# A change to a kernel

A Trainium2 kernel in Tile. Each change is traced through the code before it is run; then its result is given, and at the end why.

## The inputs

From the reference program:

~~~python
D_MODEL = 1024
BATCH = 1
SEQ = 512
DEPTH = 2
ATTN_WIDTH = D_MODEL // 2
HEAD_DIM = 64
N_ATTN_HEADS = ATTN_WIDTH // HEAD_DIM
CONV_WIDTH = D_MODEL - ATTN_WIDTH
CONV_K = 3
DILATED_BRANCHES = ((128, 1), (512, 4), (2048, 16))
BLOCK = 128
D_FF = 2816
N_SUB = 3
N_MOD = 3
IN_COLS = 3 * ATTN_WIDTH + 3 * CONV_WIDTH
EPS = 1e-6
NEG = -1e30
kernel_name = "hymba_dilated_attn_shortconv_macaron"
_drawn_inputs = setup_inputs
def setup_inputs(seed: int = 0) -> dict:
    key = jax.random.key(seed)
    ks = jax.random.split(key, 14)
    D = D_MODEL
    nrm = jax.random.normal
    return {
        "x": nrm(ks[0], (BATCH, SEQ, D), jnp.float32),
        "c": nrm(ks[1], (BATCH, D), jnp.float32),
        "w_ada": nrm(ks[2], (DEPTH, D, N_SUB * N_MOD * D), jnp.float32) * (0.5 * D ** -0.5),
        "b_ada": nrm(ks[3], (DEPTH, N_SUB * N_MOD * D), jnp.float32) * 0.02,
        "norm_g": 1.0 + 0.02 * nrm(ks[4], (DEPTH, N_SUB, D), jnp.float32),
        "w_in": nrm(ks[5], (DEPTH, D, IN_COLS), jnp.float32) * D ** -0.5,
        "q_norm_g": 1.0 + 0.02 * nrm(ks[6], (DEPTH, HEAD_DIM), jnp.float32),
        "k_norm_g": 1.0 + 0.02 * nrm(ks[7], (DEPTH, HEAD_DIM), jnp.float32),
        "conv_w": nrm(ks[8], (DEPTH, CONV_K, CONV_WIDTH), jnp.float32) * CONV_K ** -0.5,
        "conv_b": nrm(ks[9], (DEPTH, CONV_WIDTH), jnp.float32) * 0.02,
        "w_out": nrm(ks[10], (DEPTH, D, D), jnp.float32) * D ** -0.5,
        "ffn_w1": nrm(ks[11], (DEPTH, 2, D, 2 * D_FF), jnp.float32) * D ** -0.5,
        "ffn_w2": nrm(ks[12], (DEPTH, 2, D_FF, D), jnp.float32) * D_FF ** -0.5,
    }
def setup_inputs(seed=0):
    import zlib
    import numpy as np
    out = dict(_drawn_inputs(seed))
    spreads = {}
    factors = {'norm_g': 3.993, 'q_norm_g': 34.151, 'k_norm_g': 34.321, 'conv_b': 29.23}
    for name, (base, spread) in spreads.items():
        noise = np.random.default_rng([zlib.crc32(name.encode()), seed]).standard_normal(out[name].shape)
        drawn = base * np.exp(spread * noise) if base else spread * noise
        out[name] = __import__('jax').numpy.asarray(drawn.astype(out[name].dtype))
    for name, factor in factors.items():
        out[name] = (out[name] * factor).astype(out[name].dtype)
    return out
~~~

## The kernel

This version passes the check below.

~~~python
import math
from contextlib import ExitStack, nullcontext
import numpy as np
import concourse.bass as bass
import concourse.tile as tile
from concourse import mybir
from concourse._compat import with_exitstack
F32 = mybir.dt.float32
F32R = mybir.dt.float32r
BF16 = mybir.dt.bfloat16
I32 = mybir.dt.int32
AF = mybir.ActivationFunctionType
ALU = mybir.AluOpType
AX = mybir.AxisListType
D = 1024
S = 512
DEPTH = 2
KD = D // 128
HEADS = 8
HD = 64
DFF = 2816
NF = DFF // 128
EPS = 1e-6
NEG = -1e30
NP = NF // 2
PARTS = ((0, 4), (4, 4), (8, 3))
MIXER = (("heads", 0), ("heads", 1), ("conv", 0), ("heads", 2), ("heads", 3), ("conv", 1), ("conv", 2), ("conv", 3))
SUMMED = 1536
ROOTED = 2560
DRAINED = 3328
PACE = 768
LATER = 2048
EARLY = 128
AHEAD = 2
LOADED = 2
SUMS = 2
MOVING = {2: 0, 1: 1, 3: 2, 5: 3, 7: 4, 6: 5, 4: 6, 11: 1, 12: 0, 13: 1, 14: 0, 21: 6, 22: 2, 23: 6, 24: 2}
SPLIT = 3
HALVES = (slice(0, 256), slice(256, 512))
def _units(t):
    for l in range(DEPTH):
        for s in range(3):
            if s == 1:
                for kind, n in MIXER:
                    if kind == "heads":
                        for u in range(4):
                            yield ("qkv", l, n, u), t["w_qkv"][l, n, u], 768
                    else:
                        for c in (2, 1, 0):
                            yield ("gcu", l, n, c), t["w_gcu"][l, n, c], D
                for j in range(KD):
                    yield ("out", l, j), t["w_out"][l, j], D
                continue
            which = s // 2
            for group in _ffn_order():
                for u in group:
                    if u[0] == "part":
                        p = u[1]
                        for j in range(KD):
                            src = t["w2a"][l, which, p, j] if p < 2 else t["w2b"][l, which, j]
                            yield ("w2", l, which, p, j), src, 2 * PARTS[p][1] * 128
                    elif u[1] < 20:
                        yield ("w1", l, which, *u), t["w1"][l, which, u[0]], D
def _ffn_order():
    order = [[(0, 11), (0, 12)], [(0, 13), (0, 14)], [(0, 21), (0, 22)], [(0, 23), (0, 24)], [(1, 1), (1, 2)]]
    ends = [p0 + n - 1 for p0, n in PARTS]
    for n in range(1, NP - 2):
        order += [[(n, 5)], [(n, 6)]]
        if n - 1 in ends:
            order += [[("part", ends.index(n - 1))]]
        order += [[u] for u in ((n + 1, 1), (n, 7), (n + 1, 2), (n, 4), (n, 3))]
    n, m = NP - 2, NP - 1
    order += [[u] for u in ((n, 5), (n, 6), (m, 1), (n, 7), (m, 2), (m, 5), (m, 6), (n, 4), (m, 7), (n, 3), (m, 4),
                            (m, 3))]
    return order + [[("part", len(PARTS) - 1)]]
@with_exitstack
def trunk(ctx: ExitStack, tc: tile.TileContext, t: dict):
    nc = tc.nc
    PSUM = bass.MemoryType.PSUM
    base = ctx.enter_context(tc.tile_pool(name="base", bufs=1))
    wp = ctx.enter_context(tc.tile_pool(name="wp", bufs=1))
    tmp = ctx.enter_context(tc.tile_pool(name="tmp", bufs=1))
    psum = ctx.enter_context(tc.tile_pool(name="psum", bufs=1, space=PSUM))
    def acc_bank():
        return psum.tile([128, 512], F32, name="acc", tag="acc", bufs=6)
    def tp_bank(dt=F32):
        return psum.tile([128, 512], dt, name="tp", tag="tp", bufs=2)
    s_bank = acc_bank
    def half_kb(name):
        return tmp.tile([128, S], F32, name=name, tag="ev", bufs=8)
    def sums():
        return tmp.tile([128, S], F32, name="ssq", tag="ssq", bufs=1)
    cb = base.tile([128, D], F32, name="cb")
    x = [base.tile([128, S], F32, name=f"x{j}") for j in range(KD)]
    par = base.tile([128, t["par"].shape[1]], F32, name="par")
    b_ada = par[:, 0:144].rearrange("p (l s m j) -> p l s m j", l=DEPTH, s=3, m=3)
    norm_g = par[:, 144:192].rearrange("p (l s j) -> p l s j", l=DEPTH, s=3)
    conv_w = par[:, 192:216].rearrange("p (l j k) -> p l j k", l=DEPTH, j=4)
    conv_b = par[:, 216:224].rearrange("p (l j) -> p l j", l=DEPTH)
    ident = base.tile([128, 128], F32, name="ident")
    mask = base.tile([128, 512], F32, name="mask")
    identr = base.tile([128, 128], F32R, name="identr")
    ones = base.tile([128, 1], F32, name="ones")
    nc.vector.memset(ones, 1.0)
    row = base.tile([1, 128], F32, name="row")
    nc.vector.memset(row, 1.0)
    qkg = base.tile([128, DEPTH, 4, HD], F32, name="qkg")
    def late_constants():
        nc.sync.dma_start(mask, t["mask"])
        nc.sync.dma_start(qkg.rearrange("p l q h -> p (l q h)"), t["qkg"].to_broadcast([128, DEPTH * 4 * HD]))
        nc.vector.tensor_copy(identr, ident)
        for l in range(DEPTH):
            nc.vector.tensor_scalar(qkg[:, l, 0:2], qkg[:, l, 0:2], HD ** -0.5, None, op0=ALU.mult)
    def raw_tile():
        return wp.tile([128, 1024], F32, name="raw", tag="raw", bufs=5)
    def load(src, n=1024):
        raw = raw_tile()[:, :n]
        nc.sync.dma_start(raw, src)
        return raw
    def halves(key, raw, n=1024):
        pool, bufs = place.get(key, (wp, 4))
        hi = pool.tile([128, 1024], F32R, name="whi", tag="whi", bufs=bufs)[:, :n]
        lo = pool.tile([128, 1024], F32R, name="wlo", tag="wlo", bufs=bufs)[:, :n]
        nc.scalar.activation(hi, raw, AF.Copy)
        nc.vector.tensor_tensor(out=lo, in0=raw, in1=hi.bitcast(F32), op=ALU.subtract)
        return hi, lo
    order = list(_units(t))
    loaded, fetched = {}, []
    blocks = {}
    sum_pool = []
    def add_block(out, src):
        nc.gpsimd.dma_start(out, src, accum_op=ALU.add)
    def load_unit(key, src, n):
        if key[0] != "w1":
            return load(src, n)
        b11, b12, b21, b22 = (src[b] for b in range(4))
        pair, which = key[:4], key[4]
        if which > 10:
            return load(src[which - 11])
        b = blocks.setdefault(pair, {})
        if which == 1:
            b[11] = sum_pool[0].tile([128, 1024], F32, name="left", tag="left", bufs=3)
            nc.sync.dma_start(b[11], b11)
            return b[11]
        if which == 5:
            b["sum"] = sum_pool[0].tile([128, 1024], F32, name="sum", tag="sum", bufs=2)
            nc.sync.dma_start(b["sum"], b21)
            add_block(b["sum"], b22)
            return b["sum"]
        if which == 2:
            b[12] = load(b12)
            return b[12]
        return load(b22) if which == 4 else None
    def split_unit(key, raw, src, n):
        if key[0] != "w1" or key[4] > 10:
            return halves(key, raw, n)
        pair, which = key[:4], key[4]
        b = blocks[pair]
        if which == 6:
            raw = b.pop("sum")
        elif which == 7:
            raw = b.pop(11)
        elif which == 3:
            raw = blocks.pop(pair)[12]
        out = halves(key, raw)
        if which == 1:
            nc.scalar.activation(raw, raw, AF.Copy, scale=-1.0)
        elif which == 5:
            nc.vector.tensor_tensor(out=raw, in0=raw, in1=b[11], op=ALU.add)
            add_block(b[11], src[2])
        elif which == 6:
            nc.vector.tensor_tensor(out=b[12], in0=b[12], in1=raw, op=ALU.subtract)
        return out
    place = {}
    lead = [AHEAD, LOADED, SUMS]
    hold = [len(order)]
    def fetch(upto):
        for i in range(min(upto + lead[1] + lead[2], len(order))):
            key, src, n = order[i]
            if i not in loaded and (i < upto + lead[1] or key[0] == "w1" and key[4] == 5):
                loaded[i] = load_unit(key, src, n)
        for i in range(len(fetched), min(upto, hold[0])):
            key, src, n = order[i]
            fetched.append(split_unit(key, loaded[i], src, n))
            loaded[i] = None
    used = [0]
    def weights(*key):
        i = used[0]
        used[0] += 1
        assert order[i][0] == key, (order[i][0], key)
        fetch(i + 1 + lead[0])
        return fetched[i]
    steps = []
    def after(columns, step):
        steps.append([columns, step])
    def tick(columns):
        if steps:
            steps[0][0] -= columns
            while steps and steps[0][0] <= 0:
                over, step = steps.pop(0)
                step()
                if steps:
                    steps[0][0] += over
    def flush():
        while steps:
            steps.pop(0)[1]()
    def bulk(out, a, b, first, last):
        product(out, a, b, first, last)
        tick(out.shape[-1])
    def product(out, a, b, first, last):
        nc.tensor.matmul(out, a[0], b[0], start=first, stop=False)
        nc.tensor.matmul(out, a[0], b[1], start=False, stop=False)
        nc.tensor.matmul(out, a[1], b[0], start=False, stop=last)
    def shared_bulk(out, a, b, first):
        for i, (p, q) in enumerate(((a[0], b[0]), (a[0], b[1]), (a[1], b[0]))):
            nc.tensor.matmul(out, p, q, start=first and i == 0, stop=i == 2, skip_group_check=True)
        tick(out.shape[-1])
    mods = {}
    def mod_tile(l, s):
        raw = base.tile([128, 3, KD], F32, name=f"mod{l}{s}")
        fin = base.tile([128, 3, KD], F32, name=f"fin{l}{s}")
        mods[l, s] = raw, fin
        return raw, fin
    def ada_load(l, s, m, j):
        w = wp.tile([128, D], F32, name="ada", tag="ada", bufs=2)
        nc.sync.dma_start(w, t["w_ada"][l, (s * 3 + m) * KD + j])
        return w
    def ada_job(w, l, s, m, j):
        raw, _ = mods[l, s]
        nc.vector.scalar_tensor_tensor(w, w, 1.0, cb, op0=ALU.mult, op1=ALU.mult,
                                       accum_out=raw[:, m, j:j + 1])
    def ada_norm(l, s, j):
        raw, fin = mods[l, s]
        nc.vector.tensor_tensor(out=fin[:, 0:2, j], in0=raw[:, 0:2, j], in1=b_ada[:, l, s, 0:2, j], op=ALU.add)
        nc.vector.scalar_tensor_tensor(fin[:, 1, j], fin[:, 1, j], 1.0, norm_g[:, l, s, j],
                                       op0=ALU.add, op1=ALU.mult)
    def ada_gate(l, s):
        raw, fin = mods[l, s]
        nc.vector.tensor_tensor(out=fin[:, 2], in0=raw[:, 2], in1=b_ada[:, l, s, 2], op=ALU.add)
        if s != 1:
            nc.vector.tensor_scalar(fin[:, 2], fin[:, 2], 0.5, None, op0=ALU.mult)
    jobs = []
    ended = []
    ready = []
    def next_job(n=1):
        for _ in range(n):
            if jobs:
                fetch_job(2)
                f, args = jobs.pop(0)
                w = ready.pop(0)
                with tc.issue_after(ended[0].ins) if ended else nullcontext():
                    f(*w, *args)
    def fetch_job(n):
        for f, args in jobs[len(ready):n]:
            ready.append([ada_load(*args)] if f is ada_job else [])
    def later(l, s):
        def gate(l, s):
            for j in range(KD):
                jobs.append((ada_job, (l, s, 2, j)))
            jobs.append((ada_gate, (l, s)))
        def norm(l, s):
            mod_tile(l, s)
            for j in range(KD):
                for m in range(2):
                    jobs.append((ada_job, (l, s, m, j)))
            jobs.append((ada_norm, (l, s, slice(0, KD))))
        if s == 0:
            gate(l, 0 if l == 0 else 1)
            if l == 0:
                norm(l, 1)
                gate(l, 1)
            norm(l, 2)
            if l > 0:
                gate(l, 2)
        elif l + 1 < DEPTH:
            gate(l, 2)
            norm(l + 1, 0)
            gate(l + 1, 0)
            norm(l + 1, 1)
    def rsqrt(ss, n, inv):
        def small(dt=F32):
            return tmp.tile([128, 8], dt, name="sm", tag="sm", bufs=24)[:, :n]
        def product(p, q):
            o = small()
            nc.vector.tensor_tensor(out=o, in0=p, in1=q, op=ALU.mult)
            return o
        def line(p, k, c, dt=F32):
            o = small(dt)
            nc.vector.tensor_scalar(o, p, k, c, op0=ALU.mult, op1=ALU.add)
            return o
        def joined(p, c, q, op):
            o = small()
            nc.vector.scalar_tensor_tensor(o, p, c, q, op0=op, op1=ALU.mult)
            return o
        a = line(ss, inv, EPS)
        y = line(a.bitcast(I32), -0.5, float(0x5F1FFFF9), I32).bitcast(F32)
        k = 0.703952253
        y = joined(joined(product(y, y), -k, a, ALU.mult), k * 2.38924456, y, ALU.add)
        e = product(product(y, y), a)
        return joined(product(line(e, 0.375, -1.25), e), 1.875, y, ALU.add)
    def squares(acc, j, cols):
        if j == 0:
            nc.scalar.activation(acc[:, cols], x[j][:, cols], AF.Square)
            return
        sq = half_kb("sq")[:, :cols.stop - cols.start]
        nc.scalar.activation(sq, x[j][:, cols], AF.Square)
        nc.vector.tensor_tensor(out=acc[:, cols], in0=acc[:, cols], in1=sq, op=ALU.add)
    def inv_rms(acc, n):
        ss = tp_bank()
        for i in range(n):
            nc.tensor.matmul(ss[:, i:i + 1], acc[:, i * 128:(i + 1) * 128], ones, start=(i == 0), stop=(i == n - 1),
                             skip_group_check=True)
        return rsqrt(ss[:, 0:n], n, 1.0 / D)
    def spread(r, rb=None):
        n = r.shape[-1]
        rb = tp_bank() if rb is None else rb
        for i in range(n):
            nc.tensor.transpose(rb[:, i * 128:(i + 1) * 128], r[:, i:i + 1].to_broadcast([128, 128]), ident)
        return rb[:, :n * 128]
    def new_h():
        two = [base.tile([128, 14 * S], F32R, name="h", tag="h", bufs=2) for _ in range(2)]
        return [two[k // 2][:, k % 2 * 7 * S:(k % 2 + 1) * 7 * S] for k in range(KD // 2)] + two
    def plain(h):
        hh = [h[k // 2][:, k % 2 * 1024:k % 2 * 1024 + 512] for k in range(KD)]
        hl = [h[k // 2][:, k % 2 * 1024 + 512:k % 2 * 1024 + 1024] for k in range(KD)]
        return hh, hl
    def moving(h, k, which):
        o = MOVING[which] * 512
        return h[k][:, o:o + 256], h[k][:, o + 256:o + 512]
    def scaled(z, l, s, rb, cols, j):
        nc.vector.scalar_tensor_tensor(z, x[j][:, cols], mods[l, s][1][:, 1, j:j + 1], rb, op0=ALU.mult, op1=ALU.mult)
    def shifted(hi, lo, l, s, z, j):
        shift = mods[l, s][1][:, 0, j:j + 1]
        nc.scalar.activation(hi, z, AF.Identity, bias=shift)
        nc.vector.scalar_tensor_tensor(lo, z, shift, hi.bitcast(F32), op0=ALU.add, op1=ALU.subtract)
    def modulate(h, l, s, rb, cols, j):
        hh, hl = plain(h)
        z = half_kb("z")[:, :cols.stop - cols.start]
        scaled(z, l, s, rb, cols, j)
        shifted(hh[j][:, cols], hl[j][:, cols], l, s, z, j)
    class Blocks:
        def __init__(self, l, s, h, pool, first):
            self.l, self.s, self.h, self.pool = l, s, h, pool
            self.first = [v.rearrange("p (k i n) -> p k i n", k=2, i=2) for v in first]
            self.late = {}
            self.made = set()
        def shift(self, out, z, j):
            nc.scalar.activation(out, z, AF.Identity, bias=mods[self.l, self.s][1][:, 0, j:j + 1])
        def early(self, rb, k):
            z = half_kb("z").rearrange("p (i n) -> p i n", i=2)
            v = self.first[k // 2][:, k % 2]
            for i, j in enumerate((2 * k + 1, 2 * k)):
                scaled(z[:, i], self.l, self.s, rb, HALVES[0], j)
                self.shift(v[:, i], z[:, i], j)
            to = self.h[k][:, 0:1024].rearrange("p (c i n) -> p c i n", c=2, i=2)
            split(to[:, :, 0], to[:, :, 1], v)
        def put(self, two, which, v):
            o = MOVING[which] * 512
            to = self.h[KD // 2 + two].rearrange("p (k c) -> p k c", k=2)[:, :, o:o + 512]
            split(to[:, :, 0:256], to[:, :, 256:512], v)
        def combine(self, out, a, b):
            nc.vector.tensor_tensor(out=out, in0=a, in1=b, op=ALU.subtract)
        def second(self, rb, two):
            b12, b22 = [self.pool.tile([128, S], F32, name="tv", tag="tv", bufs=4)
                        .rearrange("p (k n) -> p k n", k=2) for _ in range(2)]
            for i, v in enumerate((b12, b22)):
                for k in range(2):
                    j = 4 * two + 2 * k + i
                    scaled(v[:, k], self.l, self.s, rb, HALVES[1], j)
                    self.shift(v[:, k], v[:, k], j)
                self.put(two, 21 + i, v)
            self.late[two] = b12, b22, half_kb("t").rearrange("p (k n) -> p k n", k=2)
            self.made.update((p, two) for p in (21, 22, 23, 24, 3))
        def t1(self, two):
            b12, b22, t = self.late[two]
            self.combine(t, b12, self.first[two][:, :, 1])
            self.put(two, 5, t)
            self.made.add((5, two))
        def t2(self, two):
            b12, b22, t = self.late[two]
            self.combine(t, b22, t)
            self.put(two, 6, t)
            self.made.add((6, two))
        def t3(self, two):
            b12, b22, t = self.late[two]
            self.combine(b12, b12, b22)
            self.put(two, 7, b12)
            self.made.add((7, two))
        def t4(self, two):
            b12, b22, t = self.late[two]
            self.combine(t, self.first[two][:, :, 0], t)
            self.put(two, 4, t)
            self.made.add((4, two))
    def split(hi, lo, v):
        nc.scalar.activation(hi, v, AF.Copy)
        return nc.vector.tensor_tensor(out=lo, in0=v, in1=hi.bitcast(F32), op=ALU.subtract)
    class Tail:
        blocks = []
        def __init__(self, l, s):
            self.l, self.s = l, s
            self.nl, self.ns = (l, s + 1) if s < 2 else (l + 1, 0)
            self.last = self.nl == DEPTH
            if not self.last:
                self.acc = sums()
        def add(self, j, ps, cols, done):
            gate = mods[self.l, self.s][1][:, 2, j:j + 1]
            nc.vector.scalar_tensor_tensor(x[j][:, cols], ps, gate, x[j][:, cols], op0=ALU.mult, op1=ALU.add)
            if done and self.last:
                nc.sync.dma_start(t["out"][j][:, cols], x[j][:, cols])
            elif done:
                squares(self.acc, j, cols)
        def run(self, ks, key, done, pool=None, side_by_side=0, late=None, then=None):
            ws = {}
            n = len(ks) + (late is not None)
            def products(ps, j, cols, which):
                for i in which:
                    a = [w[:, i * 128:(i + 1) * 128] for w in ws[j]]
                    bulk(ps, a, [v[:, cols] for v in ks[i]], i == 0, i == n - 1)
            def part(j, cols):
                ps = acc_bank()[:, :cols.stop - cols.start]
                products(ps, j, cols, range(n))
                self.add(j, ps, cols, done)
            full = KD - SPLIT if done else KD
            j0 = 0
            if side_by_side:
                banks = [acc_bank() for _ in range(2)]
                for j in range(2):
                    ws[j] = weights(*key, j)
                    products(banks[j], j, slice(0, S), range(n - side_by_side))
                if late:
                    ks.append(late())
                for j in range(2):
                    products(banks[j], j, slice(0, S), range(n - side_by_side, n))
                    self.add(j, banks[j], slice(0, S), done)
                if then:
                    then()
                j0 = 2
            for j in range(j0, full):
                if not done:
                    next_job()
                ws[j] = weights(*key, j)
                part(j, slice(0, S))
                if not done and j < KD - 1:
                    next_job()
            if full == KD:
                return None
            for j in range(full, KD):
                ws[j] = weights(*key, j)
            fetch(used[0] + (4 if key[0] == "out" else 4 - SPLIT))
            h = blocks = None
            if not self.last:
                h = new_h()
                blocks = Blocks(self.nl, self.ns, h, *pool()) if self.ns != 1 else None
            def norm(cols):
                r = []
                after(SUMMED, lambda: r.append(inv_rms(self.acc[:, cols], 2)))
                after(SUMMED if blocks and cols.start else ROOTED, lambda: r.append(spread(r[0])))
                return r
            def change(half, r):
                for j in range(KD):
                    after(EARLY, lambda j=j: modulate(h, self.nl, self.ns, r[1], HALVES[half], j))
            r = None
            for cols in HALVES:
                for j in range(full, KD):
                    part(j, cols)
                if self.last:
                    continue
                flush()
                r = norm(cols)
                if cols.start:
                    continue
                if blocks:
                    for k in range(KD // 2):
                        after(EARLY, lambda k=k, r=r: blocks.early(r[1], k))
                else:
                    change(0, r)
            if blocks:
                self.blocks[:] = [blocks]
                for two in range(2):
                    after(EARLY, lambda two=two: blocks.second(r[1], two))
                for step in (blocks.t1, blocks.t2, blocks.t3):
                    for two in range(2):
                        after(LATER, lambda step=step, two=two: step(two))
            elif not self.last:
                change(1, r)
            return h
    def evacuation(l, which, hid_pool):
        banks, sums_of = {}, {}
        hid = {}
        waiting = []
        def opened():
            while waiting:
                in_halves(*waiting.pop(0))
        def silu(v):
            nc.scalar.activation(v, v, AF.Silu)
        def added(n, i, bank):
            v = sums_of[n, i]
            nc.vector.tensor_tensor(out=v, in0=bank, in1=v, op=ALU.add)
            return v
        def copied(n, i):
            sums_of[n, i] = half_kb("ev")
            nc.scalar.activation(sums_of[n, i], banks[n, "a"], AF.Copy)
        def hidden(n, half, gate, up):
            v = half_kb("hid")
            nc.vector.tensor_tensor(out=v, in0=up, in1=gate, op=ALU.mult)
            if hid_pool:
                in_halves(n, half, v)
            else:
                waiting.append((n, half, v))
        def in_halves(n, half, v):
            if n not in hid:
                hp = hid_pool[0]
                hid[n] = [hp.tile([128, 2, S], F32R, name=m, tag=m, bufs=PARTS[0][1]) for m in ("hidh", "hidl")]
            a, b = [z[:, :, HALVES[half]] for z in hid[n]]
            ended[:] = [split(a, b, v.rearrange("p (f n) -> p f n", f=2))]
        def done(n, p):
            if p == 1:
                copied(n, 1)
            elif p == 2:
                silu(added(n, 1, banks.pop((n, "b"))))
            elif p == 6:
                copied(n, 2)
            elif p == 7:
                copied(n, 3)
                added(n, 3, banks[n, "c"])
            elif p == 4:
                hidden(n, 0, sums_of.pop((n, 1)), banks.pop((n, "a")))
            elif p == 3:
                gate = added(n, 2, banks.pop((n, "c")))
                silu(gate)
                hidden(n, 1, gate, sums_of.pop((n, 3)))
                sums_of.pop((n, 2))
            elif p in (12, 22):
                sums_of[n, p] = half_kb("ev")
                nc.scalar.activation(sums_of[n, p], banks.pop((n, BANKS[p])), AF.Silu)
            elif p in (14, 24):
                hidden(n, p // 20, sums_of.pop((n, p - 2)), banks.pop((n, BANKS[p])))
        return banks, done, hid, opened
    BANKS = {1: "a", 6: "a", 7: "a", 4: "a", 2: "b", 5: "c", 3: "c",
             11: 11, 12: 11, 13: 21, 14: 21, 21: 12, 22: 12, 23: 22, 24: 22}
    kept = {}
    class Feed:
        def __init__(self, l, which, h, group, banks):
            self.h, self.group, self.banks = h, group, banks
            self.opened = set()
            self.ws = []
            for n, p in group:
                if p == 11:
                    hold[0] = used[0] + 4
                self.ws.append(kept.pop(p) if p > 20 else weights("w1", l, which, n, p))
                if 10 < p < 20:
                    kept[p + 10] = self.ws[-1]
                if p in (1, 2, 5, 11, 13, 21, 23):
                    banks[n, BANKS[p]] = acc_bank()
                    self.opened.add((n, p))
        def step(self, k):
            for (n, p), w in zip(self.group, self.ws):
                while (2 < p < 10 or p > 20) and (p, k // 2) not in Tail.blocks[0].made:
                    steps.pop(0)[1]()
                for f in range(2):
                    o = (f * 4 + k) * 128
                    shared_bulk(self.banks[n, BANKS[p]][:, f * 256:f * 256 + 256], [v[:, o:o + 128] for v in w],
                                moving(self.h, k, p), (n, p) in self.opened and k == f == 0)
    def feed(l, which, h, group, banks, done):
        f = Feed(l, which, h, group, banks)
        for k in range(KD // 2):
            f.step(k)
        for n, p in group:
            done(n, p)
        if group[-1][1] > 20:
            release(group[-1][1] == 24)
    def release(last):
        if last:
            hold[0] = len(order)
            for two in range(2):
                after(LATER, lambda two=two: Tail.blocks[0].t4(two))
        else:
            hold[0] += 2
        fetch(used[0] + (AHEAD if last else 2))
    def ffn(l, s, h, carried, groups=()):
        which = s // 2
        tail = Tail(l, s)
        later(l, s)
        pool = []
        banks, done, hid, opened = evacuation(l, which, pool)
        todo = _ffn_order()
        if groups:
            todo = todo[groups[1]:]
            groups[0](banks, done)
        while todo[0][0] != (1, 4):
            feed(l, which, h, todo.pop(0), banks, done)
        flush()
        carried.close()
        stack = ExitStack()
        pool.append(stack.enter_context(tc.tile_pool(name="hid", bufs=1)))
        opened()
        for at, group in enumerate(todo):
            if group[0][0] != "part":
                feed(l, which, h, group, banks, done)
                if group[0][1] in (7, 3):
                    left = len(jobs) - (2 * KD - 1) * sum(g[0][0] == "part" and g[0][1] < len(PARTS) - 1 for g in todo[at:])
                    places = sum(g[0][1] in (7, 3) for g in todo[at:])
                    next_job(max(0, -(-left // places)))
                continue
            p = group[0][1]
            p0, np = PARTS[p]
            ks = [[z[:, f] for z in hid[n]] for n in range(p0, p0 + np) for f in range(2)]
            def room():
                hp = pool[0]
                return (stack.enter_context(tc.tile_pool(name="next", bufs=1)),
                        [hp.tile([128, D], F32, name="hva", tag=m, bufs=PARTS[0][1]) for m in ("hidh", "hidl")])
            out = tail.run(ks, ("w2", l, which, p), p == len(PARTS) - 1, room, 2 if p == len(PARTS) - 1 else 0)
        assert not jobs, len(jobs)
        return out, stack
    def mixer(l, s, h):
        hh, hl = plain(h)
        spare = [z[:, 4 * S:] for z in h[:KD // 2]]
        turns = {"v": 0, "abb": 0}
        def spare_part(name, n):
            i = turns[name]
            turns[name] = (i + 1) % (12 if name == "v" else 6)
            per = 3 * S // n
            return spare[i // per + (0 if name == "v" else 2)][:, i % per * n:i % per * n + n]
        tail = Tail(l, s)
        mix = ExitStack()
        mp = mix.enter_context(tc.tile_pool(name="mix", bufs=1))
        finished = set()
        y = {}
        def project(g):
            ws = [weights("qkv", l, g, u) for u in range(4)]
            qk, v = [], []
            for pair in ((0, 1), (2, 3)):
                if g == 0 and pair[0]:
                    flush()
                banks = [acc_bank()[:, :384] for _ in pair]
                for k in range(KD):
                    o = (k % 2) * 384
                    for b, ps in zip(pair, banks):
                        tb = slice(b * 128, (b + 1) * 128)
                        bulk(ps, (hh[k][:, tb], hl[k][:, tb]), [w[:, o:o + 384] for w in ws[k // 2]],
                             k == 0, k == KD - 1)
                ss = tmp.tile([128, 8], F32, name="sm", tag="sm", bufs=24)
                raw = []
                for i, ps in enumerate(banks):
                    sq = mp.tile([128, 256], F32, name="qq", tag="qq", bufs=2)
                    nc.scalar.activation(sq, ps[:, 0:256], AF.Square)
                    nc.vector.reduce_sum(ss[:, 4 * i:4 * i + 4], sq.rearrange("p (a h) -> p a h", h=HD), axis=AX.X)
                    vt = spare_part("v", 256).rearrange("p (i m h) -> p i m h", i=2, m=2)
                    split(vt[:, :, 0], vt[:, :, 1], ps[:, 256:384].rearrange("p (i h) -> p i h", h=HD))
                    v.append(vt)
                    qn = mp.tile([128, 256], F32, name="qn", tag="qn", bufs=3).rearrange("p (a h) -> p a h", h=HD)
                    nc.vector.tensor_tensor(out=qn, in0=ps[:, 0:256].rearrange("p (a h) -> p a h", h=HD),
                                            in1=qkg[:, l], op=ALU.mult)
                    raw.append(qn)
                r = rsqrt(ss, 8, 1.0 / HD)
                for i, qn in enumerate(raw):
                    nc.vector.tensor_tensor(out=qn, in0=qn, op=ALU.mult,
                                            in1=r[:, 4 * i:4 * i + 4, None].to_broadcast([128, 4, HD]))
                    qt = mp.tile([128, 6, 2, HD], F32R, name="qk", tag="qk", bufs=4)
                    split(qt[:, 0:2, 0], qt[:, 0:2, 1], qn[:, 0:2])
                    split(qt[:, 2:4], qt[:, 4:6], qn[:, 2:4, None, :].to_broadcast([128, 2, 2, HD]))
                    qk.append(qt)
            return qk, v
        def attend(g, qk, v):
            y[g] = mp.tile([128, S], F32, name="ya", tag="y", bufs=8)
            stacks = [[None] * 3 for _ in range(2)]
            probs, moved = {}, {}
            def lift(i, n):
                stacks[i][n] = stack(qk, i + 2 * n)
            def soften(b, i):
                probs[b, i] = softmax(b, stacks[i])
            def turn(b, i):
                half = b // 2
                if b % 2 == 0:
                    moved[half, i] = [mp.tile([128, 4, 256], F32R, name=n, tag=n, bufs=2) for n in ("ph", "pl")]
                    for z in moved[half, i]:
                        nc.gpsimd.memset(z[:, 2 * half + 1, 0:128].bitcast(F32), 0.0)
                p = probs.pop((b, i))
                pt = tp_bank()
                for c in range(b + 1):
                    nc.tensor.transpose(pt[:, c * 128:(c + 1) * 128], p[:, c * 128:(c + 1) * 128], ident)
                hi, lo = [z[:, 0:b + 1, (b % 2) * 128:(b % 2 + 1) * 128] for z in moved[half, i]]
                split(hi, lo, pt[:, :(b + 1) * 128].rearrange("p (c n) -> p c n", n=128))
            def weigh(half, i):
                ps = s_bank()[:, :256]
                n = 2 * half + 2
                for c in range(n):
                    for m, z in enumerate(moved[half, i]):
                        nc.tensor.matmul(ps, v[c][:, i], z[:, c], start=c == m == 0, stop=c == n - 1 and m == 1)
                rows, others = slice(64 * i, 64 * i + 64), slice(64 - 64 * i, 128 - 64 * i)
                out = y[g][rows, HALVES[half]]
                nc.scalar.activation(out, ps[others], AF.Copy)
                nc.vector.tensor_tensor(out=out, in0=ps[rows], in1=out, op=ALU.add)
            todo = [(lift, i, n) for n in range(3) for i in range(2)]
            todo += [(soften, b, i) for b in range(2) for i in range(2)]
            todo += [(turn, 0, 0), (turn, 0, 1), (soften, 2, 0), (turn, 1, 0), (soften, 2, 1), (turn, 1, 1),
                     (soften, 3, 0), (weigh, 0, 0), (soften, 3, 1), (weigh, 0, 1)]
            todo += [(turn, b, i) for b in (2, 3) for i in range(2)]
            todo += [(weigh, 1, i) for i in range(2)]
            for n, (f, *args) in enumerate(todo):
                after(PACE if n else DRAINED, lambda f=f, args=args: f(*args))
            after(0, lambda: finished.add(g))
        def stack(qk, c):
            ps = tp_bank(F32R)
            for b in range(4):
                nc.tensor.transpose(ps[:, b * 128:(b + 1) * 128], qk[b][:, c], identr)
            st = spare_part("abb", S)
            nc.scalar.activation(st, ps.bitcast(F32), AF.Copy)
            return st
        def softmax(b, stacks):
            a, b1, b2 = stacks
            w = (b + 1) * 128
            n = max(w, 256)
            ps = s_bank()
            nc.tensor.matmul(ps[:, :n], a[:, b * 128:w], b1[:, :n], start=True, stop=False)
            nc.tensor.matmul(ps[:, :n], a[:, b * 128:w], b2[:, :n], start=False, stop=True)
            p = half_kb("p")[:, :w]
            m = tmp.tile([128, 8], F32, name="sm", tag="sm", bufs=24)
            nc.vector.tensor_tensor_reduce(out=p, in0=ps[:, :w], in1=mask[:, 512 - w:], scale=-1.0,
                                           scalar=3.0e38, op0=ALU.add, op1=ALU.min, accum_out=m[:, 0:1])
            nc.scalar.activation(p, p, AF.Exp, bias=m[:, 0:1], scale=-1.0, accum_out=m[:, 1:2])
            nc.vector.reciprocal(m[:, 2:3], m[:, 1:2])
            nc.vector.tensor_scalar(p, p, m[:, 2:3], None, op0=ALU.mult)
            return p
        def conv(j):
            ps = [None] * 3
            for c in (2, 1, 0):
                w = weights("gcu", l, j, c)
                p = acc_bank()
                for k in range(KD):
                    bulk(p, [v[:, k * 128:(k + 1) * 128] for v in w], (hh[k], hl[k]), k == 0, k == KD - 1)
                ps[c] = p
            gb, gc, u = ps
            cu = mp.tile([128, S + 2], F32, name="cu", tag="cu", bufs=1)
            nc.gpsimd.memset(cu[:, 0:2], 0.0)
            nc.scalar.activation(cu[:, 2:], u, AF.Copy)
            nc.vector.tensor_tensor(out=cu[:, 2:], in0=gc, in1=cu[:, 2:], op=ALU.mult)
            yt = mp.tile([128, S], F32, name="yc", tag="y", bufs=8)
            cw = conv_w[:, l, j]
            nc.scalar.activation(yt, cu[:, 2:], AF.Identity, bias=conv_b[:, l, j:j + 1], scale=cw[:, 2:3])
            nc.vector.scalar_tensor_tensor(yt, cu[:, 1:S + 1], cw[:, 1:2], yt, op0=ALU.mult, op1=ALU.add)
            nc.vector.scalar_tensor_tensor(yt, cu[:, 0:S], cw[:, 0:1], yt, op0=ALU.mult, op1=ALU.add)
            nc.vector.tensor_tensor(out=yt, in0=gb, in1=yt, op=ALU.mult)
            y[4 + j] = yt
        for kind, n in MIXER:
            if kind == "heads":
                attend(n, *project(n))
            else:
                conv(n)
        while finished < {0, 1, 2}:
            steps.pop(0)[1]()
        ks = []
        yh, yl = hh, hl
        yh[0], yl[0] = [tmp.tile([128, S], F32R, name="y0", tag="ev", bufs=8) for _ in range(2)]
        def halved(i, k):
            split(yh[i], yl[i], y[k])
            return yh[i], yl[i]
        for i, k in enumerate((4, 5, 6, 7, 0, 1, 2)):
            ks.append(halved(i, k))
        stack = ExitStack()
        op = []
        def last_heads():
            flush()
            return halved(KD - 1, 3)
        def room():
            mix.close()
            open_sums()
            op.append(stack.enter_context(tc.tile_pool(name="out", bufs=1)))
            for j in range(KD - SPLIT, KD):
                place["out", l, j] = op[0], SPLIT
        return tail.run(ks, ("out", l), True, lambda: (op[0], first_tiles(op[0])), 1, last_heads, room), stack
    def first_tiles(pool):
        return [pool.tile([128, D], F32, name="hva", tag="hva", bufs=2) for _ in range(2)]
    def open_sums():
        sum_stack.append(ExitStack())
        sum_pool[:] = [sum_stack[0].enter_context(tc.tile_pool(name="sum", bufs=1))]
    sum_stack = []
    mod_tile(0, 0)
    open_sums()
    stack = ExitStack()
    sp = stack.enter_context(tc.tile_pool(name="start", bufs=1))
    ada = []
    def load_ada():
        ada.append(sp.tile([128, 2, D], F32, name="ada", tag="ada", bufs=3))
        nc.sync.dma_start(ada[-1], t["w_ada"][0, 0:2 * KD].rearrange("(m j) p n -> j p m n", m=2)[len(ada) - 1])
    c = [half_kb("c")[0:1] for _ in range(2)]
    for half in range(2):
        nc.sync.dma_start(c[half], t["c"][:, half * 512:half * 512 + 512])
    load_ada()
    for j in range(KD):
        nc.sync.dma_start(x[j], t["xT"][j])
        if j == 3:
            nc.sync.dma_start(ident, t["ident"])
            nc.sync.dma_start(par, t["par"])
    load_ada()
    lead[:] = 0, 0, 0
    fetch(4)
    for half in range(2):
        ps = acc_bank()
        cols = slice(half * 512, half * 512 + 512)
        nc.tensor.matmul(ps, row, c[half], start=True, stop=True)
        nc.scalar.activation(cb[:, cols], ps, AF.Silu)
    for m in range(2):
        ada_job(ada[0][:, m], 0, 0, m, 0)
    acc = sums()
    for j in range(KD):
        squares(acc, j, slice(0, S))
    load_ada()
    load_ada()
    rb = spread(inv_rms(acc, 4), acc_bank())
    h = new_h()
    first = Blocks(0, 0, h, sp, first_tiles(sp))
    Tail.blocks[:] = [first]
    def side_by_side(banks, done):
        plain_groups = _ffn_order()[:4]
        feeds = [Feed(0, 0, h, sum(plain_groups[i:i + 2], []), banks) for i in (0, 2)]
        for k in range(KD // 2):
            for j in (2 * k, 2 * k + 1):
                for m in range(2) if j else ():
                    ada_job(ada[j][:, m], 0, 0, m, j)
                if j and len(ada) < KD:
                    load_ada()
            ada_norm(0, 0, slice(2 * k, 2 * k + 2))
            first.early(rb[:, 0:256], k)
            feeds[0].step(k)
            if k % 2:
                first.second(rb[:, 256:512], k // 2)
                feeds[1].step(k - 1)
                feeds[1].step(k)
        lead[:] = AHEAD, LOADED, SUMS
        for step in (first.t1, first.t2, first.t3):
            for two in range(2):
                after(LATER, lambda step=step, two=two: step(two))
        for group in plain_groups:
            for n, p in group:
                done(n, p)
        release(True)
        late_constants()
    groups = (side_by_side, 4)
    for l in range(DEPTH):
        for s in range(3):
            if s == 1:
                stack.close()
                sum_stack.pop().close()
                h, stack = mixer(l, s, h)
            else:
                h, stack = ffn(l, s, h, stack, groups)
                groups = ()
    stack.close()
    sum_stack.pop().close()
def _mask():
    p = np.arange(128)[:, None]
    s = np.arange(512)[None, :]
    dist = 384 + p - s
    n = np.zeros((128, 512), np.int64)
    for window, dilation in ((128, 1), (512, 4), (2048, 16)):
        n += (dist >= 0) & (dist <= window) & (dist % dilation == 0)
    return np.where(n > 0, np.log(np.maximum(n, 1)), NEG).astype(np.float32)
def _laid_out(inp):
    c = np.ascontiguousarray
    a = {k: np.asarray(v) for k, v in inp.items()}
    out = {}
    out["c"] = c(a["c"].reshape(1, D))
    out["xT"] = c(a["x"][0].T.reshape(KD, 128, S))
    out["w_ada"] = c(a["w_ada"].transpose(0, 2, 1).reshape(DEPTH, 72, 128, D))
    out["par"] = c(np.concatenate([
        a["b_ada"].reshape(DEPTH * 72, 128).T,
        a["norm_g"].reshape(DEPTH * 3 * KD, 128).T,
        a["conv_w"].reshape(DEPTH, 3, 4, 128).transpose(3, 0, 2, 1).reshape(128, 24),
        a["conv_b"].reshape(DEPTH * 4, 128).T], axis=1))
    out["ident"] = np.eye(128, dtype=np.float32)
    out["mask"] = _mask()
    q, k = a["q_norm_g"], a["k_norm_g"]
    out["qkg"] = c(np.stack([q, q, k, k], axis=1).reshape(1, DEPTH * 4 * HD))
    w = a["w_in"]
    qkv = w[:, :, :1536].reshape(DEPTH, 4, 2, 128, 3, 4, 128)
    out["w_qkv"] = c(qkv.transpose(0, 5, 1, 3, 2, 4, 6).reshape(DEPTH, 4, 4, 128, 768))
    gcu = w[:, :, 1536:].reshape(DEPTH, KD, 128, 3, 4, 128)
    out["w_gcu"] = c(gcu.transpose(0, 4, 3, 2, 1, 5).reshape(DEPTH, 4, 3, 128, D))
    wo = a["w_out"].reshape(DEPTH, KD, 128, KD, 128)
    wo = np.concatenate([wo[:, 4:], wo[:, :4]], axis=1)
    out["w_out"] = c(wo.transpose(0, 3, 2, 1, 4).reshape(DEPTH, KD, 128, D))
    w1 = a["ffn_w1"].reshape(DEPTH, 2, KD // 2, 2, 128, 2, NP, 2, 128)
    out["w1"] = c(w1.transpose(0, 1, 6, 5, 3, 4, 7, 2, 8).reshape(DEPTH, 2, NP, 4, 128, D))
    w2 = a["ffn_w2"].reshape(DEPTH, 2, NF, 128, KD, 128)
    wa = w2[:, :, :16].reshape(DEPTH, 2, 2, 8, 128, KD, 128)
    out["w2a"] = c(wa.transpose(0, 1, 2, 5, 4, 3, 6).reshape(DEPTH, 2, 2, KD, 128, D))
    out["w2b"] = c(w2[:, :, 16:].transpose(0, 1, 4, 3, 2, 5).reshape(DEPTH, 2, KD, 128, 768))
    return out
def kernel(**inputs):
    import concourse.bacc as bacc
    from concourse.bass_utils import run_bass_kernel_spmd as run
    nc = bacc.Bacc("TRN2", target_bir_lowering=False, num_devices=1, dynamic_dma_scratch_size=1024)
    arrays, aps = {}, {}
    for name, a in _laid_out(inputs).items():
        arrays[f"in_{name}"] = a
        aps[name] = nc.dram_tensor(f"in_{name}", a.shape, F32, kind="ExternalInput").ap()
    aps["out"] = nc.dram_tensor("out_0", (KD, 128, S), F32, kind="ExternalOutput").ap()
    with tile.TileContext(nc) as tc:
        trunk(tc, aps)
    r = run(nc, [arrays], core_ids=[0])
    out = r.results[0]["out_0"]
    return np.ascontiguousarray(out.reshape(D, S).T)[None]
~~~

## The check

Each version is built for the chip and then run in the instruction-level simulator with its race detector on. The run must end, and the outputs must be finite and agree with the reference within bounds. A version can fail by a data race, a semaphore race, a deadlock, NaN or inf, wrong values, a read of memory that it has not written, or a refusal by the build. The simulator fills memory that was never written with NaN and refuses most reads of bytes that still belong to an earlier tile. Tile gives a tile its slot at its first write; tiles of one tag take their slots in the order in which the code first writes them, while other ready work may be reordered; a deadlock over slots is found when the kernel is built. The race detector takes semaphore waits and drains, with what follows from them, as order. Queue order serves between TensorE's matmuls and transposes, except in the row-tile case below; on another engine it does not order a compute instruction's write after an earlier compute instruction's read, whatever the distance. It also counts as data races, when nothing orders them, two engines on one PSUM bank and 32-partition quadrant, reads included; two matmuls from different row tiles of one tiling mode into one bank and quadrant; and two Pool instructions in which different Q7 cores both read or both write the same 16 partitions, the cores being counted from each operand's start partition. A wait on an engine's compute instruction covers its earlier compute instructions. Most reads of SBUF or PSUM bytes last written under another tensor's name are refused, padding included.

## Change 1, to the kernel above

~~~diff
--- before.py
+++ after.py
@@ -594,13 +594,16 @@
         stack = ExitStack()
         pool.append(stack.enter_context(tc.tile_pool(name="hid", bufs=1)))
         opened()
+        share = 0
         for at, group in enumerate(todo):
             if group[0][0] != "part":
                 feed(l, which, h, group, banks, done)
-                if group[0][1] in (7, 3):
-                    left = len(jobs) - (2 * KD - 1) * sum(g[0][0] == "part" and g[0][1] < len(PARTS) - 1 for g in todo[at:])
-                    places = sum(g[0][1] in (7, 3) for g in todo[at:])
-                    next_job(max(0, -(-left // places)))
+                left = len(jobs) - (2 * KD - 1) * sum(g[0][0] == "part" and g[0][1] < len(PARTS) - 1 for g in todo[at:])
+                places = sum(g[0][0] != "part" for g in todo[at:])
+                share += max(0, left) / places
+                if share >= 1 or places == 1:
+                    next_job(round(share))
+                    share = 0
                 continue
             p = group[0][1]
             p0, np = PARTS[p]
~~~

### Trace

1. The diff has one hunk, in `ffn`. `share = 0` is added before the loop. The test `if group[0][1] in (7, 3)` is dropped, so `left` is computed after every non-part group. `places` now counts all non-part groups left. `share` accumulates `max(0, left) / places`, and `next_job(round(share))` runs once `share >= 1` or at the last place. It touches the issue order of `ada_job`, `ada_norm` and `ada_gate`, the `ada` tag (bufs=2) in `wp`, and the `mod`/`fin` tiles in `base`. No shape or allocation size changes.

2. The queue for l=0, s=0 comes from `later`. `gate` appends 8 `ada_job` and one `ada_gate`, 9 in all. `norm` appends 16 + 1 = 17. The calls are gate(0,0), norm(0,1), gate(0,1), norm(0,2): 9 + 17 + 9 + 17 = 52. `side_by_side` calls its `ada_job` directly and takes nothing from this queue. `ada_gate(0, 0)` is therefore job number 9.

3. The groups in `todo` start from (1,4). First come (1,4) and (1,3); then n=2 and n=3 with 7 each; then (4,5) and (4,6). That is 18 groups before part 0, since `ends` is 3, 7, 10 and part 0 stands at n=4. Between part 0 and part 1 there are 5 + 21 + 2 = 28, and after part 1 there are 5 + 12 = 17. Total: 63.

4. When must gate(0,0) be ready? `Tail.add` reads `gate = mods[self.l, self.s][1][:, 2, j:j + 1]`, which is `fin00[:, 2, j]`. The only writer of that row is `ada_gate`: `nc.vector.tensor_tensor(out=fin[:, 2], ...)` and the scaling by 0.5. `ada_norm` writes only rows 0 and 1. In part 0, `side_by_side` is 0 and `done` is False, so j=0 runs one `next_job()`, then `weights`, then `part(0, ...)` with its `add`. Eight jobs must thus have run before part 0.

5. In the old code, the places before part 0 are (1,3), (2,7), (2,3), (3,7), (3,3), out of 19. With left = 52 - 30 = 22: ceil(22/19)=2, ceil(20/18)=2, ceil(18/17)=2, ceil(16/16)=1, ceil(15/15)=1. The sum is 8, and the `next_job()` at j=0 runs the ninth, `ada_gate`. The margin was zero.

6. In the new code, left is 22 with places 63, 62, 61: 0.349 + 0.355 + 0.361 = 1.065, so one job after the third group. Left 21 over 60, 59, 58 gives 1.068, one job. Left 20 over 57, 56, 55 gives 1.072; left 19 over 54, 53, 52 gives 1.076; left 18 over 51, 50, 49 gives 1.080; left 17 over 48, 47, 46 gives 1.085. Two shares never reach 1. After 18 groups exactly 6 jobs have run.

7. Part 0, j=0: `next_job()` runs job 7, an `ada_job`. Then `add(0, ...)` reads `fin00[:, 2, 0:1]`. Job 8 comes after that part, and job 9, `ada_gate`, before j=1. Could the scheduler lift `ada_gate` ahead of the read? Dependencies follow traced order, so a write traced later is a write after a read and stays behind it. The `fin00` slot exists from `ada_norm`, but row 2 has never been written; the tile lies in `base`, has its own name and is never reused. The scalar operand is unwritten memory.

8. The same recurs at l=0, s=2, where the queue is again 9 + 17 + 9 + 17 = 52 with gate(0,2) in front. At l=1, s=0 the queue is 35, and its own gate(1,0) was queued in the previous ffn, so it is unaffected. At l=1, s=2 it is empty and `max(0, left)` gives zero.

9. Does `assert not jobs` hold? At `places == 1`, `share` includes `left / 1`, so `round(share)` is at least `left`; the two parts have taken 15 each, and part 2 is `done` and takes none. The queue empties. `next_job` tolerates an empty queue through `if jobs`.

10. Is the `ada` tag safe? `fetch_job(2)` keeps at most two loads ahead with bufs=2, and pops follow in order; a different spacing alters no pairing. `ended[0]` is set by the `opened()` call before the loop, so `issue_after` points backwards.

11. Weighing: the build should finish. The certain fault on every schedule is part 0's first `scalar_tensor_tensor`, which takes its gate from row 2 of `fin00` two jobs before anything writes it. The NaN it would put into `x[0]` is the consequence of that unwritten read, so the read ranks first and NaN second.

Verdict before the run: it reads memory that it has not written, or goes out of bounds (chance of passing: 3 in 100).

### Result

The version read memory that it had not written, or went out of bounds.

~~~text
RuntimeError: Attempt to read data for sbuf tensor fin00_86 (id: 23) accessed memory that's uninitialized
~~~

## Trying a fix

Step 7 found it: `fin00` in the message is part 0's gate tile, read with 6 jobs run where step 4 requires 8. The repair must finish a `Tail`'s own gate jobs before part 0's first `add`. A deadline share does so and also covers step 8's case while keeping the even spread.

~~~diff
--- before.py
+++ after.py
@@ -601,5 +601,7 @@
                 left = len(jobs) - (2 * KD - 1) * sum(g[0][0] == "part" and g[0][1] < len(PARTS) - 1 for g in todo[at:])
                 places = sum(g[0][0] != "part" for g in todo[at:])
-                share += max(0, left) / places
+                own = sum(args == (l, s) or args[:3] == (l, s, 2) for _, args in jobs)
+                ahead = next(i for i, g in enumerate(todo[at:]) if g[0][0] == "part")
+                share += max(0, left / places, own / ahead)
                 if share >= 1 or places == 1:
                     next_job(round(share))
~~~

With `own` 9 and `ahead` 18, each pair of groups reaches a share just above 1; the last pair gives 1/2 + 1/1 = 1.5, which rounds to 2. Ten jobs run before part 0, `ada_gate` among them. The remaining 42 leave 12 beyond the two parts' 30, spread over 45 groups, and the last place empties the queue. At l=1, s=0 `own` is 0. The new job spacing could still upset slot order, but no tile is added, so passing is likely. Chance of passing: 88 in 100.

The patched version passed the check.

The run confirms that the patched version reads no unwritten memory and agrees with the reference; it was not run on a chip. The patch cures the fault, since `ada_gate` now precedes part 0. The 6 and 8 named before the patch count the jobs run before part 0; at the read itself, after the `next_job()` at j=0, 7 had run where 9 are needed. It gives up some of the even spread: about one job per two groups before part 0, two after the last of them, then 12 over 45 groups. Running outstanding gate jobs just before part 0 would also mend it, but bunched.

## Why change 1 failed

The deciding rule is that for most reads a tile's memory must be written by an instruction traced before the one that reads it, a scalar operand included; that a read of unwritten memory fails a version comes from the check, and the message reports the breach. Before the change only the round-up at the five places protected these lines, with the `next_job()` at j=0 and no job to spare. A chip would be harmed too: at j=0 the code multiplies part 0's product by whatever those bytes hold.

The trace in hindsight. Steps 6 and 7 decided it, and both hold. The first result settles the unwritten read. The recurrence at l=0, s=2 in step 8 was not reached by the failing run, but follows from the same counts; the patched version removes it as well, because `own` counts the gate jobs of whichever `l` and `s` the pass has.

To carry over. When a change repaces a queue of deferred jobs, find the first reader of each job's result and count how many jobs have run by then, before and after.
